# A change to a kernel

A Trainium2 kernel in Tile. Each change is traced through the code before it is run; then its result is given, and at the end why.

## The inputs

From the reference program:

~~~python
D_MODEL = 1024
BATCH = 1
SEQ = 256
DEPTH = 2
N_MIXERS = 2
SB_HEADS = 16
SB_HEAD_DIM = D_MODEL // SB_HEADS
Q_BLOCK = 128
D_RNN = (D_MODEL * 5) // 4
LRU_BLOCKS = 10
LRU_BLOCK_W = D_RNN // LRU_BLOCKS
CONV_W = 4
LRU_C = 8.0
D_FF = ((8 * D_MODEL // 3 + 127) // 128) * 128
N_SUB = 3
MACARON_W = 0.5
EPS = 1e-6
N_SB_LAYERS = (DEPTH + 1) // 2
N_LRU_LAYERS = DEPTH // 2
kernel_name = "hybrid_stickbreak_rglru_macaron_adaln"
_drawn_inputs = setup_inputs
def setup_inputs(seed: int = 0) -> dict:
    key = jax.random.key(seed)
    ks = jax.random.split(key, 24)
    D = D_MODEL
    f32 = jnp.float32
    nrm = lambda k, shape, s: jax.random.normal(k, shape, f32) * s
    x = nrm(ks[0], (BATCH, SEQ, D), 1.0)
    c = nrm(ks[1], (BATCH, D), 1.0)
    mod_w = nrm(ks[2], (DEPTH, D, N_SUB * 3 * D), 0.2 * D ** -0.5)
    mod_b = nrm(ks[3], (DEPTH, N_SUB * 3 * D), 0.05)
    norm_g = 1.0 + nrm(ks[4], (DEPTH, N_SUB, D), 0.02)
    ffn_w_gu = nrm(ks[5], (DEPTH, 2, D, 2 * D_FF), D ** -0.5)
    ffn_w_down = nrm(ks[6], (DEPTH, 2, D_FF, D), D_FF ** -0.5)
    sb_w_qkv = nrm(ks[7], (N_SB_LAYERS, D, 3 * D), D ** -0.5)
    sb_w_o = nrm(ks[8], (N_SB_LAYERS, D, D), D ** -0.5)
    lru_w_in = nrm(ks[9], (N_LRU_LAYERS, D, 2 * D_RNN), D ** -0.5)
    lru_conv_w = nrm(ks[10], (N_LRU_LAYERS, CONV_W, D_RNN), CONV_W ** -0.5)
    lru_conv_b = nrm(ks[11], (N_LRU_LAYERS, D_RNN), 0.02)
    lru_w_r = nrm(ks[12], (N_LRU_LAYERS, LRU_BLOCKS, LRU_BLOCK_W, LRU_BLOCK_W), LRU_BLOCK_W ** -0.5)
    lru_b_r = nrm(ks[13], (N_LRU_LAYERS, D_RNN), 0.1)
    lru_w_i = nrm(ks[14], (N_LRU_LAYERS, LRU_BLOCKS, LRU_BLOCK_W, LRU_BLOCK_W), LRU_BLOCK_W ** -0.5)
    lru_b_i = nrm(ks[15], (N_LRU_LAYERS, D_RNN), 0.1)
    a_c = jax.random.uniform(ks[16], (N_LRU_LAYERS, D_RNN), f32, 0.9, 0.999)
    a0 = a_c ** (1.0 / LRU_C)
    lru_lambda = jnp.log(a0) - jnp.log1p(-a0)
    lru_w_out = nrm(ks[17], (N_LRU_LAYERS, D_RNN, D), D_RNN ** -0.5)
    final_norm_g = 1.0 + nrm(ks[18], (D,), 0.02)
    return {"x": x, "c": c, "mod_w": mod_w, "mod_b": mod_b, "norm_g": norm_g,
            "ffn_w_gu": ffn_w_gu, "ffn_w_down": ffn_w_down,
            "sb_w_qkv": sb_w_qkv, "sb_w_o": sb_w_o,
            "lru_w_in": lru_w_in, "lru_conv_w": lru_conv_w, "lru_conv_b": lru_conv_b,
            "lru_w_r": lru_w_r, "lru_b_r": lru_b_r, "lru_w_i": lru_w_i, "lru_b_i": lru_b_i,
            "lru_lambda": lru_lambda, "lru_w_out": lru_w_out, "final_norm_g": final_norm_g}
def setup_inputs(seed=0):
    import zlib
    import numpy as np
    out = dict(_drawn_inputs(seed))
    spreads = {}
    factors = {'lru_b_r': 8.0, 'lru_b_i': 3.405, 'final_norm_g': 2.909}
    for name, (base, spread) in spreads.items():
        noise = np.random.default_rng([zlib.crc32(name.encode()), seed]).standard_normal(out[name].shape)
        drawn = base * np.exp(spread * noise) if base else spread * noise
        out[name] = __import__('jax').numpy.asarray(drawn.astype(out[name].dtype))
    for name, factor in factors.items():
        out[name] = (out[name] * factor).astype(out[name].dtype)
    return out
~~~

## The kernel

This version passes the check below. Parts that the changes do not touch are left out, as marked.

~~~python
from contextlib import ExitStack
import concourse.bass as bass
import concourse.tile as tile
from concourse import mybir
from concourse._compat import with_exitstack
F32 = mybir.dt.float32
F32R = mybir.dt.float32r
BF16 = mybir.dt.bfloat16
AF = mybir.ActivationFunctionType
ALU = mybir.AluOpType
PSUM = bass.MemoryType.PSUM
P = 128
T = 256
TX = T + 2
D = 1024
KD = D // P
DFF = 2816
NF = DFF // P
DR = 1280
NR = DR // P
NB = NR // 2
S = 384
EPS = 1e-6
NEG = -1e30
LRU_C = 8.0
MAC = 0.5
CH = 2048
HALF = 1024
SQ = 8
NFIRST = 2
LAT0, RATE0, RATE = 950.0, 390.0, 360.0
SMALL = (1, 7)
NA = 2
HXPAD, HKPAD, ARPAD = 112, 16, 176
KICKS = (2, 3, 7, 9, 11, 15, 19)
OFF_NG = 0
OFF_MB = OFF_NG + 6 * KD
OFF_FG = OFF_MB + 2 * 9 * KD
OFF_CW = OFF_FG + KD
OFF_CB = OFF_CW + 4 * NR
OFF_BR = OFF_CB + NR
OFF_BI = OFF_BR + NR
OFF_LAM = OFF_BI + NR
NPAR = OFF_LAM + NR
NP0 = OFF_MB + 3 * KD
TABLES = {
    "silu": "silu_and_others",
    "sqrt": "sqrt_and_others",
    "lnexp": "natural_log_exp_and_others",
    "sig": "sigmoid_and_others",
    "exp": "exp_and_others",
    "gelu": "gelu_apprx_tanh_and_others",
}
TABLE_NS = 1283.0
CELL = P
LOOK, MARGIN = 6, 500.0
class Space:
    def __init__(self, name, cells, view, prev=()):
        self.name, self.cells, self.view, self.prev = name, cells, view, prev
        self.queue, self.head, self.live = [], 0, 0
        self.exclusive = False
        self.last = 0.0
        self.free = [0.0] * cells
    def fit(self, n):
        best = None
        for a in range(self.cells - n + 1):
            part = self.free[a : a + n]
            if None in part:
                continue
            t = max(part)
            if best is None or t < best[0]:
                best = (t, a)
        return best
    def drained(self):
        return self.head == len(self.queue) and self.live == 0
class Buf:
    def __init__(self, space=None, n=1, ap=None, name=""):
        self.space, self.n, self.fixed, self.name = space, n, ap, name
        self.at, self.uses, self.hist, self.all, self.users = None, 0, {}, [], []
    def __call__(self):
        return self.fixed if self.fixed is not None else self.space.view(self.at, self.n)
class Op:
    __slots__ = ("eng", "cost", "fn", "deps", "succ", "left", "ready", "allocs", "bufs", "table", "prio", "nominal",
                 "start", "end", "seq", "soft", "lat")
LAT = {"PE": 230.0, "ACT": 210.0, "DVE": 170.0, "DMA": 3500.0, "POOL": 200.0}
START = {"PE": 1170.0, "DVE": 2840.0, "ACT": 1960.0, "DMA": 1750.0}
SAME = {"PE": 0.0, "ACT": 140.0, "DVE": 60.0, "DMA": 0.0, "POOL": 100.0}
class Program:
    def __init__(self):
        self.ops, self.loads = [], {}
        self.pe = 0.0
    def op(self, eng, cost, fn, r=(), w=(), after=(), table=None, lat=None):
        o = Op()
        o.eng, o.cost, o.fn, o.table, o.lat = eng, cost, fn, table, lat
        o.deps, o.succ, o.allocs, o.seq = {}, [], [], len(self.ops)
        o.nominal = self.pe if eng == "PE" else None
        if eng == "PE":
            self.pe += cost
            self.last_pe = o
        bufs = set()
        for acc, write in ((r, False), (w, True)):
            for b in acc:
                b, part = b if isinstance(b, tuple) else (b, None)
                bufs.add(b)
                if write and b.space is not None and not b.hist:
                    o.allocs.append(b)
                    b.space.queue.append(b)
                parts = list(b.hist) if part is None else [part, None]
                for q in parts:
                    h = b.hist.get(q)
                    if h is None:
                        continue
                    if h[0] is not None:
                        o.deps[h[0]] = True
                    if write:
                        for x in h[1]:
                            o.deps.setdefault(x, False)
                if write:
                    if part is None:
                        b.hist = {None: [o, []]}
                    else:
                        b.hist[part] = [o, []]
                else:
                    b.hist.setdefault(part, [None, []])[1].append(o)
        for x in after:
            o.deps.setdefault(x, False)
        o.deps.pop(o, None)
        for b in bufs:
            b.uses += 1
            b.users.append(o)
            if b.space is not None and b.space.exclusive:
                for x in b.all:
                    if x.eng != eng:
                        o.deps[x] = True
                b.all.append(o)
        o.bufs = bufs
        self.ops.append(o)
        return o
    @staticmethod
    def lag(a, b, data):
        if a.eng == b.eng:
            return SAME[a.eng] if data else 0.0
        return (a.lat or LAT[a.eng]) if data else 100.0
    def schedule(self):
        ops = self.ops
        for o in ops:
            for d, data in o.deps.items():
                d.succ.append((o, data))
        spaces = {b.space for o in ops for b in o.bufs if b.space is not None}
        for o in ops:
            o.soft = []
        for sp in spaces:
            alloc = {b: o for o in ops for b in o.allocs if b.space is sp}
            j, used = 0, 0
            for i, b in enumerate(sp.queue):
                if i:
                    alloc[sp.queue[i - 1]].soft.append((alloc[b], False))
                while j < len(sp.queue) and used + sp.queue[j].n <= sp.cells:
                    used += sp.queue[j].n
                    j += 1
                if j < len(sp.queue):
                    a = alloc[sp.queue[j]]
                    for u in b.users:
                        if u.seq < a.seq:
                            u.soft.append((a, True))
                used -= b.n
        for o in reversed(ops):
            p = o.nominal if o.nominal is not None else self.pe + 1e5
            for s, data in o.succ:
                p = min(p, s.prio - o.cost - self.lag(o, s, data))
            for s, held in o.soft:
                p = min(p, s.prio - (o.cost + 100.0 if held else 0.0))
            o.prio = p
        for o in ops:
            o.left, o.ready = len(o.deps), 0.0
        free = {e: START.get(e, 0.0) for e in LAT}
        cand = {e: [] for e in LAT}
        for o in ops:
            if not o.left:
                cand[o.eng].append(o)
        table = None
        order = []
        busy, gap, loads = 0.0, None, self.loads
        late = 0.0
        queue = {e: sorted((o for o in ops if o.eng == e), key=lambda o: (o.prio, o.seq)) for e in ("ACT", "DVE")}
        head = {e: 0 for e in queue}
        for o in ops:
            o.start = None
        def guess(o, depth):
            t = 0.0
            for d, data in o.deps.items():
                if d.start is not None:
                    t = max(t, d.end + self.lag(d, o, data))
                elif depth == 0:
                    return None
                else:
                    g = guess(d, depth - 1)
                    if g is None:
                        return None
                    t = max(t, max(g, free[d.eng]) + d.cost + self.lag(d, o, data))
            return t
        def wait_for(e, t, o):
            q = queue[e]
            while head[e] < len(q) and q[head[e]].start is not None:
                head[e] += 1
            n, i = 0, head[e]
            slack = o.prio + late - t
            while n < LOOK and i < len(q):
                u = q[i]
                i += 1
                if u.start is not None:
                    continue
                n += 1
                if u is o or u.prio >= o.prio:
                    break
                g = guess(u, 3)
                if g is None or g >= t + o.cost or g <= t:
                    continue
                if u.prio + late - g < o.cost and u.prio + late - g < slack - MARGIN:
                    return g
            return None
        def possible(o):
            t = o.ready
            for b in o.allocs:
                sp = b.space
                if sp.queue[sp.head] is not b:
                    return None
                for q in sp.prev:
                    if not q.drained():
                        return None
                    t = max(t, q.last)
                f = sp.fit(b.n)
                if f is None:
                    return None
                t = max(t, f[0])
            return t
        while len(order) < len(ops):
            best, again = None, False
            for e, c in cand.items():
                ok = []
                for o in c:
                    t = possible(o)
                    if t is not None:
                        ok.append((max(t, free[e]), o))
                if not ok:
                    continue
                t0 = min(t for t, _ in ok) + 60.0
                pick = None
                for t, o in ok:
                    if t > t0:
                        continue
                    p = o.prio
                    if o.table is not None and o.table != table:
                        p += 4000.0
                    if pick is None or (p, o.seq) < pick[:2]:
                        pick = (p, o.seq, t, o)
                if e in queue:
                    g = wait_for(e, pick[2], pick[3])
                    if g is not None:
                        fits = [(o.prio, o.seq, t, o) for t, o in ok
                                if t + o.cost <= g + 100.0 and (o.table is None or o.table == table)]
                        if fits:
                            pick = min(fits, key=lambda v: v[:2])
                        else:
                            free[e] = min(g, pick[2] + 150.0)
                            again = True
                            continue
                if best is None or (pick[2], pick[0]) < best[:2]:
                    best = (pick[2], pick[0], pick[3])
            if best is None and again:
                continue
            if best is None:
                raise RuntimeError("no operation can go on")
            t, _, o = best
            cand[o.eng].remove(o)
            if o.eng == "ACT":
                if t - busy >= TABLE_NS and (gap is None or t - busy > gap[0]):
                    gap = (t - busy, o)
# ... lines 279 to 285 left out
                busy = t + o.cost
            o.start, o.end = t, t + o.cost
            free[o.eng] = o.end
            if o.eng == "PE":
                late = t - o.nominal
            for b in o.allocs:
                sp = b.space
                sp.head += 1
                sp.live += 1
                b.at = sp.fit(b.n)[1]
                for i in range(b.at, b.at + b.n):
                    sp.free[i] = None
            for b in o.bufs:
                b.uses -= 1
                if b.uses == 0 and b.space is not None:
                    sp = b.space
                    sp.live -= 1
                    t = o.end + 120.0 if b.hist else o.end
                    b.rel = max(getattr(b, "rel", 0.0), t)
                    for i in range(b.at, b.at + b.n):
                        sp.free[i] = b.rel
                    sp.last = max(sp.last, b.rel)
                else:
                    b.rel = max(getattr(b, "rel", 0.0), o.end + 120.0)
            for s, data in o.succ:
                s.left -= 1
                s.ready = max(s.ready, o.end + self.lag(o, s, data))
                if not s.left:
                    cand[s.eng].append(s)
            order.append(o)
        return sorted(order, key=lambda o: o.start)
def c_act(n, psum=False, ptr=0):
    return (51.0 if psum else 93.0) + 0.8333 * n + 93.0 * ptr
def c_dve(n):
    return 68.0 + 1.042 * n
def c_mm(n, passes=3):
    return (432.0 if passes == 4 else 114.0 * passes) * max(n, 256) / 256
def c_dma(n, rate=RATE):
    return n * P * 4 / rate + 20.0
@with_exitstack
def trunk(ctx, tc, xT, cb, par, modw, gu0, gu, wdn, qk, wv, wo, win, wri, wout, out):
    nc = tc.nc
    act, dve, pe, pool, sp = nc.scalar, nc.vector, nc.tensor, nc.gpsimd, nc.sync
    ctx.enter_context(tc.manual_schedule())
    pr = Program()
    const = ctx.enter_context(tc.tile_pool(name="const", bufs=1))
    psum = ctx.enter_context(tc.tile_pool(name="ps", bufs=1, space=PSUM))
    def f32(ap):
        return ap.bitcast(F32)
    def ring(name, n, cols, dt=F32, pl=const, pitch=0):
        if pitch:
            whole = pl.tile([P, n * pitch], dt, tag=name, name=name)
            tiles = [whole[:, i * pitch : i * pitch + cols] for i in range(n)]
        else:
            tiles = [pl.tile([P, cols], dt, tag=f"{name}{i}", name=f"{name}{i}") for i in range(n)]
        return Space(name, n, lambda at, _: tiles[at]), tiles
# ... lines 342 to 347 left out
    const.tile([P, HXPAD], F32, tag="pad0", name="pad0")
    hxr, _ = ring("hx", 20, TX, F32R, pitch=320)
    const.tile([P, HKPAD], F32, tag="pad2", name="pad2")
# ... lines 351 to 367 left out
        def view(which):
            def v(at, n):
                enter(k)
                return phase["tiles"][which][:, at * CELL : (at + n) * CELL]
            return v
# ... lines 373 to 376 left out
    def enter(k):
        if phase["now"] == k:
            return
        assert phase["now"] == k - 1
        if phase["stack"] is not None:
            phase["stack"].close()
        st = ExitStack()
        pl = st.enter_context(tc.tile_pool(name=f"ph{k}", bufs=1, reuse_waits="tile"))
        tiles = []
        for n, c, dt in zip("rf", phases[k]["size"], (F32R, F32)):
            tiles.append(pl.tile([P, c * CELL], dt, name=f"arena{n}{k}") if c else None)
        phase.update(tiles=tiles, stack=st, now=k)
    def fixed(name, cols, dt=F32):
        return const.tile([P, cols], dt, tag=name, name=name)
# ... lines 391 to 423 left out
    def col(off, n=1):
        return pars()[:, off : off + n]
# ... lines 426 to 430 left out
    fixed("pad1", ARPAD)
    def dma(dst, src, n, w, after=(), lat=None, rate=RATE):
        return pr.op("DMA", c_dma(n, rate), lambda: sp.dma_start(dst(), src), w=w, after=after, lat=lat)
    def act_dma(dst, src, r, w, lat=2600.0):
        return pr.op("ACT", 60.0, lambda: act.dma_start(dst(), src), r, w, lat=lat)
    def A(o, i, f, n, r, w, table=None, psum=False, ptr=0, after=(), **kw):
        def fn():
            act.activation(o(), i(), f, **{k: (v() if callable(v) else v) for k, v in kw.items()})
        return pr.op("ACT", c_act(n, psum, ptr), fn, r, w, after, table)
    def V(fn, n, r, w, cost=None, ptr=0):
        return pr.op("DVE", cost or c_dve(n) + 62.0 * ptr, fn, r, w)
    def load(src, n, name, chain=None, size=HALF):
        raw = Buf(rawr, name=f"raw_{name}")
# ... lines 444 to 447 left out
        for a in range(0, n, size):
# ... lines 449 to 453 left out
            def fh(h=h, a=a, m=m):
                act.activation(h()[:, :m], raw()[:, a : a + m], AF.Copy)
            def fl(h=h, lo=lo, a=a, m=m):
                dve.tensor_tensor(lo()[:, :m], raw()[:, a : a + m], f32(h()[:, :m]), ALU.subtract)
            pr.op("ACT", c_act(m), fh, [(raw, part)], [h])
            V(fl, m, [(raw, part), h], [lo])
            res.append((h, lo))
        return res
    class Acc:
        def __init__(self, name):
            self.b = Buf(banks, name=name)
            self.started = False
        def group(self, part, o, w, wc, xs, xc, stop, parts=(None,), passes=(0, 1, 2)):
# ... lines 467 to 470 left out
            xh, xl = xs
            def fn():
                seq = ((wh, xh), (wh, xl), (wl, xh))
                for n, i in enumerate(passes):
                    u, v = seq[i]
                    pe.matmul(o(b()), wc(u()), xc(v()), start=start and n == 0, stop=stop and n == len(passes) - 1,
                              skip_group_check=True)
# ... lines 478 to 481 left out
            wr = [(b, part)] + ([(b, "start")] if start else [])
            return pr.op("PE", c_mm(n, len(passes)), fn, rd, wr)
    xs_n = [T]
    def group32(acc, part, o, w, wc, x32, xc, n, stop):
        b = acc.b
        start = not acc.started
        acc.started = True
        wb = w[0] if isinstance(w, tuple) else w
        pr.op("PE", c_mm(n, 4), lambda: pe.matmul(o(b()), wc(wb()), xc(x32()), start=start, stop=stop, skip_group_check=True),
              [w, x32] + ([] if start else [(b, "start")]), [(b, part)] + ([(b, "start")] if start else []))
    def group(acc, part, o, w, wc, xs, xc, n, stop, parts=(None,)):
        xs_n[0] = n
        return acc.group(part, o, w, wc, xs, xc, stop, parts)
    def mod_tile(l, s, w, t, after=(), lat=None, rate=RATE, raw=None):
        m = mraw[l, s, w]
        raw = raw or Buf(modr)
        load_ = dma(raw, modw[l, (s * 3 + w) * KD + t], D, [raw], after, lat, rate)
        def fn():
            dve.scalar_tensor_tensor(raw(), raw(), 1.0, cact(), ALU.mult, ALU.mult, accum_out=m()[:, t : t + 1])
        V(fn, D, [raw, cact], [raw, (m, t)])
        return load_
    def mod_final(l, s, w, t0=0, n=KD):
# ... lines 504 to 521 left out
    def add_square(gen, d):
        if d == 0:
            q = ssq[gen] = Buf(ssqr)
            A(q, x[d], AF.Square, T, [x[d]], [q])
            return
        q = Buf(sqr)
        A(q, x[d], AF.Square, T, [x[d]], [q])
        a = ssq[gen]
        if gen == "end" and d >= KD - 2:
            ssq[gen] = (a if isinstance(a, tuple) else (a,)) + (q,)
        else:
            V(lambda: dve.tensor_tensor(a(), a(), q(), ALU.add), T, [q, a], [a])
    def rstd(gen):
        qs = ssq.pop(gen)
        qs = qs if isinstance(qs, tuple) else (qs,)
        b = Buf(banks)
        for i, q in enumerate(qs):
            pr.op("PE", c_mm(T, 4), lambda i=i, q=q: pe.matmul(b()[:, :T], ones, q(), start=i == 0, stop=i == len(qs) - 1),
                  [q] + [b] * (i > 0), [b])
        r = Buf(rmsr)
        o = Buf(rstr)
        A(r, lambda: b()[:, :T], AF.Ln, T, [b], [r], table="lnexp", psum=True, ptr=1, bias=eps_t, scale=1.0 / D)
        A(o, r, AF.Exp, T, [r], [o], table="lnexp", scale=-0.5)
        return o
    def scaled(gen, d):
        gs, sh = mfin[gen + (1,)], mfin[gen + (0,)]
        hi, lo = Buf(hxr), Buf(hxr)
        gcur.setdefault(gen, []).append((hi, lo))
        c = slice(d, d + 1)
        shc = lambda: sh()[:, c].to_broadcast([P, 2])
        A(lambda: hi()[:, T:], shc, AF.Copy, 2, [(sh, d)], [(hi, 1)])
        V(lambda: dve.tensor_tensor(lo()[:, T:], shc(), f32(hi()[:, T:]), ALU.subtract), 2, [(sh, d), (hi, 1)], [(lo, 1)])
        A(lambda: hi()[:, :T], x[d], AF.Copy, T, [x[d], (gs, d)], [(hi, 0)], ptr=1, scale=lambda: gs()[:, c])
        V(lambda: dve.scalar_tensor_tensor(lo()[:, :T], x[d](), gs()[:, c], f32(hi()[:, :T]), ALU.mult, ALU.subtract), T,
          [x[d], (gs, d), (hi, 0)], [(lo, 0)], ptr=1)
    def norm_chunk(gen, d, q, plain=None):
        gs, sh = mfin[gen + (1,)], mfin[gen + (0,)]
        hp, hi, lo = Buf(hpr), Buf(hxr), Buf(hxr)
        hcur.setdefault(gen, []).append((hi, lo))
        c = slice(d, d + 1)
        V(lambda: dve.scalar_tensor_tensor(hp(), x[d](), gs()[:, c], q(), ALU.mult, ALU.mult), T, [x[d], (gs, d), q], [hp], ptr=1)
        if plain is not None:
            A(plain, hp, AF.Identity, T, [hp, (sh, d)], [plain], ptr=1, bias=lambda: sh()[:, c])
        A(lambda: hi()[:, :T], hp, AF.Identity, T, [hp, (sh, d)], [hi], ptr=1, bias=lambda: sh()[:, c])
        V(lambda: dve.scalar_tensor_tensor(lo()[:, :T], hp(), sh()[:, c], f32(hi()[:, :T]), ALU.add, ALU.subtract), T,
          [hp, (sh, d), hi], [lo], ptr=1)
    def norm(gen, q):
        for d in range(KD):
            norm_chunk(gen, d, q)
        other_copy(gen)
    def other_copy(gen, k=0):
        hi, lo = hcur[gen][k]
        h2, l2 = hkick[gen] = Buf(hkr), Buf(hkr)
        A(h2, lambda: f32(hi()[:, :T]), AF.Copy, T, [hi], [h2])
        V(lambda: dve.tensor_copy(l2(), f32(lo()[:, :T])), T, [lo], [l2])
# ... lines 577 to 582 left out
        def step(d, k):
            acc, j = place[d]
            y, yc = ys(k)
            o = lambda b: b[:, j * T : (j + 1) * T]
            if k < 2 * n32:
                c0 = (k % 2) * D + d * P
                group32(acc, j, o, ws[k], lambda u: u[:, c0 : c0 + P], y, lambda v: v[:, yc], T, False)
            else:
                group(acc, j, o, ws[k], lambda u: u[:, d * P : (d + 1) * P], y, lambda v: v[:, yc], T, k == 2 * n - 1)
        def residual(d):
            finish(gate, nxt, d, *place[d])
# ... lines 594 to 616 left out
    def finish(gate, nxt, d, acc, j):
        def fn():
            dve.scalar_tensor_tensor(x[d](), acc.b()[:, j * T : (j + 1) * T], gate()[:, d : d + 1], x[d](), ALU.mult,
                                     ALU.add)
        V(fn, T, [(acc.b, j), (gate, d), x[d]], [x[d]], ptr=1)
        add_square(nxt, d)
        if nxt != "end":
            scaled(nxt, d)
        else:
            A(x[d], x[d], AF.Copy, T, [x[d], pars], [x[d]], ptr=1, scale=lambda: col(OFF_FG + d))
# ... lines 627 to 640 left out
    def up(acc, ws, gen, kick=False, k0=0):
        first = NA if gen == (0, 0) else 0
        ks = [first] + [k for k in range(k0, KD) if k != first]
        for n, k in enumerate(ks):
            for g in range(2):
                i, c0 = (k - k0) // 4, (k - k0) % 4 * 256 + g * P
                h = hkick[gen] if kick and n == 0 else hcur[gen][k]
                group(acc, (g, 0), lambda b, g=g: b[:, g * T : (g + 1) * T], ws[i],
                      lambda u, c0=c0: u[:, c0 : c0 + P], h, lambda v: v[:, :T], T, n == len(ks) - 1)
    def kick_op(acc, j):
        b = acc.b
        pr.op("PE", 130.0, lambda: pe.matmul(b()[:, j * T : j * T + 64], zero, ident[:, :64], start=False, stop=False,
                                             skip_group_check=True), [(b, "start")], [(b, j)])
    def up_first(gen, ws, scale=(1.0, 1.0)):
# ... lines 655 to 665 left out
        def evict(i, g):
            b, t, c = accs[i][g].b, Buf(tr), Buf(bcr)
            V(lambda: dve.tensor_scalar(c()[:, :1], b()[:, T : T + 1], scale[g], None, ALU.mult), 1, [b], [c])
            V(lambda: dve.scalar_tensor_tensor(t(), b()[:, :T], scale[g], q(), ALU.mult, ALU.mult), T, [b, q], [t])
            return t, c, lambda: c()[:, :1]
# ... lines 671 to 673 left out
    def swiglu_tile(acc, y, old=None):
        b = acc.b
        sg, a = Buf(sgr), Buf(ar)
        if old is None:
            A(sg, lambda: b()[:, :T], AF.Silu, T, [(b, (0, 0))], [sg], table="silu", psum=True)
            V(lambda: dve.tensor_tensor(a(), b()[:, T:], sg(), ALU.mult), T, [(b, (1, 0)), sg], [a])
        else:
            p = old
            V(lambda: dve.tensor_tensor(p(), b(), p(), ALU.add), 2 * T, [(b, (0, 0)), (b, (1, 0)), old], [old])
            A(sg, lambda: p()[:, :T], AF.Silu, T, [old], [sg], table="silu")
            V(lambda: dve.tensor_tensor(a(), p()[:, T:], sg(), ALU.mult), T, [old, sg], [a])
        split(y, a, T)
    def split(y, a, n):
        A(y[0], a, AF.Copy, n, [a], [y[0]])
        V(lambda: dve.tensor_tensor(y[1](), a(), f32(y[0]()), ALU.subtract), n, [a, y[0]], [y[1]])
    def ffn(l, s, nxt, hook):
        j = 2 * l + (s == 2)
        R, F = new_phase(2 * NF * 2, 4 * SQ if j == 0 else 0)
        ys = []
        def tile_out():
            ys.append((Buf(R, 2), Buf(R, 2)))
            return ys[-1]
        if j == 0:
# ... lines 697 to 703 left out
            def early(k, w):
                if k == KD:
                    return
                last[:] = [mod_tile(0, 0, w, k, last, LAT0, RATE0, Buf(F, 8) if k < 2 else None)]
                m, f = mraw[0, 0, w], mfin[0, 0, w]
                mc, fc = lambda: m()[:, k : k + 1], lambda: f()[:, k : k + 1]
                if w == 0:
                    A(fc, mc, AF.Identity, 1, [(m, k), (pars, 0)], [(f, k)], ptr=1, bias=lambda: col(OFF_MB + k))
                else:
                    A(fc, mc, AF.Identity, 1, [(m, k), (pars, 0), base], [(f, k)], ptr=2, bias=lambda: base()[:, k : k + 1],
                      scale=lambda: col(OFF_NG + k))
# ... lines 715 to 731 left out
            def tiles(accs, k, ws, size, stop):
                for f in range(SQ):
                    for g in range(2):
                        i, c0 = divmod((f * 2 + g) * P, size)
                        group(accs[f], (g, 0), lambda b, g=g: b[:, g * T : (g + 1) * T], ws[i],
                              lambda u, c0=c0: u[:, c0 : c0 + P], hcur[0, 0][k], lambda v: v[:, :T], T, stop)
            def weights(src, k, rows):
                size = HALF // 2 if k in SMALL else HALF
                done = [0]
                def chain(dst, s, n, w):
                    chained(dst, s, n, w)
                    done[0] += n
                    if rows and done[0] % HALF == 0:
                        early(k + 1, 2 - done[0] // HALF)
                return load(src, CH, f"gu0_{k}", chain, size), size
# ... lines 747 to 775 left out
            def first_out(g, gr, gc, u, ur, uc):
                sg, a = Buf(sgr), Buf(ar)
                A(sg, g, AF.Silu, T, [g, gr], [sg], table="silu", ptr=1, bias=gc)
                V(lambda: dve.scalar_tensor_tensor(a(), u(), uc(), sg(), ALU.add, ALU.mult), T, [u, ur, sg], [a], ptr=1)
                split(tile_out(), a, T)
# ... lines 781 to 792 left out
    def attention(l, s, nxt, hook):
        R, F = new_phase(88, 24)
        A(lam, lambda: col(OFF_LAM, NR), AF.Abs, NR, [pars], [lam], after=[pr.last_pe])
        A(lam, lam, AF.Exp, NR, [lam], [lam], table="lnexp", scale=-1.0)
        A(lam, lam, AF.Ln, NR, [lam], [lam], table="lnexp", bias=1.0)
# ... lines 798 to 802 left out
        def v_load(fp):
            vs[fp] = (Acc(f"v{fp}"), load(wv[fp], CH, f"v{fp}"))
        def v_mm(fp, tb):
            acc, w = vs[fp]
            for k in range(KD):
# ... lines 808 to 812 left out
                acc.started = True
                def fn(start=start, k=k, hh=hh, hl=hl, wh=wh, wl=wl, c0=c0, b=b):
                    o = b()[:, tb * T : (tb + 1) * T]
                    for n, (u, v) in enumerate(((hh, wh), (hh, wl), (hl, wh))):
                        pe.matmul(o, u()[:, tb * P : (tb + 1) * P], v()[:, c0 : c0 + 256], start=start and n == 0,
                                  stop=k == KD - 1 and n == 2, skip_group_check=True)
                pr.op("PE", c_mm(T), fn, [wh, wl, hh, hl] + ([] if start else [(b, "start")]),
                      [(b, tb)] + ([(b, "start")] if start else []))
        def v_out(fp):
            acc, _ = vs[fp]
            b = acc.b
            y = Buf(R, 4, name=f"vh{fp}"), Buf(R, 4, name=f"vl{fp}")
            rd = [(b, 0), (b, 1)]
            A(y[0], b, AF.Copy, 512, rd, [y[0]], psum=True)
            V(lambda: dve.tensor_tensor(y[1](), b(), f32(y[0]()), ALU.subtract), 512, rd + [y[0]], [y[1]])
            vs[fp] = y
        def q_load(f):
            return load(qk[f], CH, f"qk{f}")
# ... lines 831 to 835 left out
                def put(g, t, rd, c):
                    cols = slice(g * T, (g + 1) * T)
                    A(lambda: y[0]()[:, cols], t, AF.Identity, T, [t, rd], [(y[0], g)], ptr=1, bias=c)
                    V(lambda: dve.scalar_tensor_tensor(y[1]()[:, cols], t(), c(), f32(y[0]()[:, cols]), ALU.add,
                                                       ALU.subtract), T, [t, rd, (y[0], g)], [(y[1], g)])
# ... lines 841 to 845 left out
            def put2(g, scale):
                b, rd = acc.b, (acc.b, (g, 0))
                cols = slice(g * T, (g + 1) * T)
                A(lambda: y[0]()[:, cols], lambda: b()[:, cols], AF.Copy, T, [rd], [(y[0], g)], psum=True, scale=scale)
                V(lambda: dve.scalar_tensor_tensor(y[1]()[:, cols], b()[:, cols], scale, f32(y[0]()[:, cols]), ALU.mult,
                                                   ALU.subtract), T, [rd, (y[0], g)], [(y[1], g)])
# ... lines 852 to 854 left out
        BL = (slice(0, T), slice(T, S))
        def blk(ap, i):
            return ap.rearrange("p (e s) -> p e s", e=2)[:, :, BL[i]]
        def hd(ap, e):
            return ap[:, e * S : (e + 1) * S]
        def scores(f):
# ... lines 861 to 863 left out
            def masked(e):
                b = zs[f][e]
                def fn():
                    diag = b().rearrange("p (e t) -> p e t", e=2)[:, :, :P]
                    pe.matmul(diag, ident, mask.rearrange("p (e t) -> p e t", e=2), start=True, stop=False,
                              skip_group_check=True)
                pr.op("PE", c_mm(T, 1), fn, [], [b])
            zb = zs[f]
            def products():
                for i, (kc, qc) in enumerate(((slice(T, T + P), slice(0, T)), (slice(T + P, 2 * T), slice(P, T)))):
                    for n, (v, w) in enumerate(((qh, qh), (qh, ql), (ql, qh))):
                        for e in range(2):
                            rows = slice(e * 64, (e + 1) * 64)
                            pe.matmul(zb[e]()[:, BL[i]], v()[rows, kc], w()[rows, qc], start=False,
                                      stop=i == 1 and n == 2, skip_group_check=True)
            for e in range(2):
                masked(e)
            pr.op("PE", 730.0, products, [qh, ql], list(zb))
            for e in range(2):
                A(lambda e=e: hd(u(), e), lambda b=zs[f][e]: b()[:, :S], AF.Abs, S, [zs[f][e]], [(u, e)], psum=True)
# ... lines 884 to 890 left out
        def sums(f):
            sp_ = ws_.pop(f)
            w = Buf(F, 6, name=f"w{f}")
            def head(e):
                b = zs[f][e]
                def fn():
                    for q in sp_:
                        pe.matmul(b()[:, :S], ntri, hd(q(), e), start=False, stop=False, skip_group_check=True)
                    for j, q in enumerate(sp_):
                        pe.matmul(b()[:, P:T], none_, hd(q(), e)[:, T:], start=False, stop=j == 1, skip_group_check=True)
                pr.op("PE", c_mm(S, 2) + c_mm(P, 2), fn, list(sp_), [b])
                A(lambda: hd(w(), e), lambda: b()[:, :S], AF.Exp, S, [b], [(w, e)], table="lnexp", psum=True)
            for e in range(2):
                head(e)
            zs.pop(f)
            y = os_[f] = Buf(R, 6, name=f"wh{f}"), Buf(R, 6, name=f"wl{f}")
            split(y, w, W2)
        def values(f):
            wh, wl = os_.pop(f)
            vh, vl = vs[f // 2]
            b = Buf(banks)
            def fn():
                for tb in range(2):
                    vc = slice(tb * T + (f % 2) * P, tb * T + (f % 2 + 1) * P)
                    o = b() if tb == 0 else b().rearrange("p (e t) -> p e t", e=2)[:, :, P:]
                    for i, (u, v) in enumerate(((vh, wh), (vh, wl), (vl, wh))):
                        pe.matmul(o, u()[:, vc], blk(v(), tb), start=tb == 0 and i == 0, stop=i == 2,
                                  skip_group_check=True)
            pr.op("PE", c_mm(512) + c_mm(T), fn, [vh, vl, wh, wl], [b])
            oh, ol = os_[f] = Buf(R, 2, name=f"oh{f}"), Buf(R, 2, name=f"ol{f}")
            for e in range(2):
                rows = slice(e * 64, (e + 1) * 64)
                bi = lambda e=e, rows=rows: b()[rows, e * T : (e + 1) * T]
                A(lambda rows=rows: oh()[rows, :], bi, AF.Copy, T, [b], [(oh, e)], psum=True)
                V(lambda rows=rows, bi=bi: dve.tensor_tensor(ol()[rows, :], bi(), f32(oh()[rows, :]), ALU.subtract), T,
                  [b, (oh, e)], [(ol, e)])
        def v_proj(fp):
            v_load(fp)
            for tb in range(2):
                v_mm(fp, tb)
            v_out(fp)
        for f in range(8):
            hook(f)
            q_proj(f)
            if f >= 2:
                values(f - 2)
            if f in (0, 1, 3, 5):
                v_proj((f + 1) // 2)
            if f >= 1:
                sums(f - 1)
            scores(f)
        def tail(c):
            if c == 0:
                values(6)
                sums(7)
            if c == 1:
                values(7)
        down(l, s, nxt, [wo[:, 2 * c : 2 * c + 2, :].rearrange("p k d -> p (k d)") for c in range(4)],
             lambda k: (os_[k], slice(0, T)), 2, lambda c: hook(8 + c), tail, kicks=(1,))
    def rglru(l, s, nxt):
        N32 = 1
        R, F = new_phase(8 * (NB - N32), 86)
        xc, rr, th, gt, sig, wg, firsts = {}, {}, {}, {}, [], {}, []
        def of(t, n):
            return t[n // 2], n % 2, slice((n % 2) * T, (n % 2 + 1) * T)
        def conv(n, evict):
            xb = Buf(xbr)
            evict(n % 2, xb)
            if n % 2 == 0:
                xc[n // 2] = Buf(F, 4)
            c, e, cs = of(xc, n)
            V(lambda: dve.tensor_scalar(c()[:, cs], xb()[:, 1 : 1 + T], col(OFF_CW + n), col(OFF_CB + n), ALU.mult,
                                        ALU.add), T, [xb, pars], [(c, e)], ptr=2)
            for tap in range(1, 4):
                V(lambda tap=tap: dve.scalar_tensor_tensor(c()[:, cs], xb()[:, 1 + tap : 1 + tap + T],
                                                           col(OFF_CW + tap * NR + n), c()[:, cs], ALU.mult, ALU.add), T,
                  [xb, pars, (c, e)], [(c, e)], ptr=1)
        def gates(n):
            acc = Acc(f"ri{n}")
            if n % 4 == 0:
                m = min(4, NR - n)
                w = wg[n // 4] = Buf(modr)
                dma(lambda: w()[:, : m * 256], wri[:, n : n + m].rearrange("p n c -> p (n c)"), m * 256, [w])
            w = wg[n // 4]
            c, e, cs = of(xc, n)
            if e == 0:
                rr[n // 2], th[n // 2] = Buf(F, 4), Buf(F, 4)
            r, t = rr[n // 2], th[n // 2]
            for g in range(2):
                c0 = (n % 4) * 256 + g * P
                b, start = acc.b, g == 0
                pr.op("PE", c_mm(T, 4), lambda g=g, c0=c0, start=start: pe.matmul(
                    b()[:, g * T : (g + 1) * T], w()[:, c0 : c0 + P], c()[:, cs], start=start, stop=True,
                    skip_group_check=True), [w, (c, e)] + ([] if start else [(b, "start")]),
                    [(b, g)] + ([(b, "start")] if start else []))
            i = Buf(sgr)
            sig.append(A(lambda: r()[:, cs], lambda: b()[:, :T], AF.Sigmoid, T, [(b, 0), pars], [(r, e)], table="sig",
                         psum=True, ptr=1, bias=lambda: col(OFF_BR + n)))
            sig.append(A(i, lambda: b()[:, T:], AF.Sigmoid, T, [(b, 1), pars], [i], table="sig", psum=True, ptr=1,
                         bias=lambda: col(OFF_BI + n)))
            sig.append(A(lambda: t()[:, cs], lambda: r()[:, cs], AF.Tanh, T, [(r, e), psp], [(t, e)], table="sig", ptr=1,
                         scale=lambda: psp()[:, n : n + 1]))
            V(lambda: dve.tensor_tensor(c()[:, cs], c()[:, cs], i(), ALU.mult), T, [(c, e), i], [(c, e)])
        def xb_proj(n2):
            if n2 == 0:
                firsts.append(up_first((l, s), [load(win[1, i], CH, f"xb{i}") for i in range(NFIRST)]))
            if n2 < NFIRST:
                ts = next(firsts[0])
                def evict(e, xb):
                    t, rd, c = ts[e]
                    A(lambda: xb()[:, 4:], t, AF.Identity, T, [t, rd], [xb], ptr=1, bias=c)
            else:
                acc = Acc(f"xb{n2}")
                up(acc, load(win[1, n2], CH, f"xb{n2}"), (l, s), True)
                def evict(e, xb):
                    A(lambda: xb()[:, 4:], lambda: acc.b()[:, e * T : (e + 1) * T], AF.Copy, T, [(acc.b, (e, 0))], [xb],
                      psum=True)
            for e in range(2):
                conv(2 * n2 + e, evict)
        def gate_proj(n2):
            acc = Acc(f"gt{n2}")
            up(acc, load(win[0, n2], CH, f"gt{n2}"), (l, s), True)
            b = acc.b
            g = gt[n2] = Buf(F, 4)
            A(g, b, AF.Copy, 2 * T, [(b, (0, 0)), (b, (1, 0))], [g], psum=True)
        for n2 in range(NB):
            xb_proj(n2)
            if n2 >= 2:
                gates(2 * n2 - 4)
                gates(2 * n2 - 3)
        gate_proj(0)
        for n in range(6, NR):
            gates(n)
        exps, sqs, ys = [], [], []
        def decay(n2):
            r, t, q = rr[n2], th[n2], Buf(F, 4)
            for e in range(2):
                n, cs = 2 * n2 + e, slice(e * T, (e + 1) * T)
                exps.append(A(lambda cs=cs: r()[:, cs], lambda cs=cs: r()[:, cs], AF.Exp, T, [(r, e), nsp], [(r, e)],
                              table="exp", ptr=1, scale=lambda n=n: nsp()[:, n : n + 1], after=sig))
            A(q, r, AF.Square, 2 * T, [(r, 0), (r, 1)], [q])
            tt = [(t, 0), (t, 1)]
            V(lambda: dve.scalar_tensor_tensor(t(), q(), 1.0, t(), ALU.add, ALU.mult), 2 * T, [q] + tt, tt)
        def scan(n2):
            r, t, c = rr[n2], th[n2], xc[n2]
            tt, cc = [(t, 0), (t, 1)], [(c, 0), (c, 1)]
            sqs.append(A(t, t, AF.Sqrt, 2 * T, tt, tt, table="sqrt", after=exps))
            V(lambda: dve.tensor_tensor(c(), c(), t(), ALU.mult), 2 * T, cc + tt, cc)
            for e in range(2):
                cs = slice(e * T, (e + 1) * T)
                V(lambda cs=cs: dve.tensor_tensor_scan(t()[:, cs], r()[:, cs], c()[:, cs], 0.0, ALU.mult, ALU.add), T,
                  [(c, e), (r, e)], [(t, e)])
        def output(n2):
            g, t = gt[n2], th[n2]
            A(g, g, AF.Gelu_apprx_tanh, 2 * T, [g], [g], table="gelu", after=sqs)
            tt = [(t, 0), (t, 1)]
            V(lambda: dve.tensor_tensor(t(), t(), g(), ALU.mult), 2 * T, tt + [g], tt)
            if n2 < N32:
                y = t
            else:
                y = Buf(R, 4), Buf(R, 4)
                A(y[0], t, AF.Copy, 2 * T, tt, [y[0]])
                V(lambda: dve.tensor_tensor(y[1](), t(), f32(y[0]()), ALU.subtract), 2 * T, tt + [y[0]], [y[1]])
            for e in range(2):
                ys.append((y, slice(e * T, (e + 1) * T)))
        for n2 in range(NB):
            decay(n2)
        for n2 in range(NB):
            scan(n2)
        for n2 in range(1, NB):
            gate_proj(n2)
        for n2 in range(NB):
            output(n2)
        down(l, s, nxt, [wout[:, 2 * c : 2 * c + 2, :].rearrange("p k d -> p (k d)") for c in range(NB)],
             lambda k: ys[k], 2, n32=N32, kicks=(N32,))
    def final():
        q = rstd("end")
        def put(d0, n, eng, queue):
            o = xall[:, d0 * T : (d0 + n) * T].rearrange("p (d t) -> p d t", d=n)
            xs = x[d0 : d0 + n]
            def scale():
                (dve if eng == "DVE" else pool).tensor_tensor(o, o, q().unsqueeze(1).to_broadcast([P, n, T]), ALU.mult)
            pr.op(eng, c_dve(n * T) if eng == "DVE" else 150.0 + 2.2 * n * T, scale, xs + [q], xs)
            if queue == "SP":
                pr.op("DMA", c_dma(n * T), lambda: sp.dma_start(out[:, d0 : d0 + n, :], o), xs, [])
            else:
                act_dma(lambda: out[:, d0 : d0 + n, :], o, xs, [])
        for d0, n, eng, queue in ((0, 1, "DVE", "SP"), (2, 2, "POOL", "ACT"), (1, 1, "DVE", "ACT"), (4, 1, "DVE", "SP"),
                                  (5, 1, "DVE", "ACT"), (6, 1, "DVE", "SP"), (7, 1, "DVE", "ACT")):
            put(d0, n, eng, queue)
    last = []
    def chained(dst, src, n, w):
        last[:] = [dma(dst, src, n, w, last, LAT0, RATE0)]
    def busy(n):
        b = Buf(banks)
        for _ in range(n):
            pr.op("PE", 430.0, lambda: [pe.matmul(b()[:, :T], zero, mask, start=True, stop=True) for _ in range(2)], [], [b], [pr.last_pe])
    def first_loads():
        c, b = Buf(modr), [Buf(banks), Buf(banks)]
        act_dma(lambda: pars()[:, :NP0], par[:, :NP0], [], [(pars, 0)])
        last[:] = [pr.op("DMA", 450.0, lambda: sp.dma_start(c()[:1, :], cb), [], [c], last, lat=LAT0 - 440.0)]
        for h in range(2):
            cs = slice(h * 512, (h + 1) * 512)
            pr.op("PE", 4 * 427.0, lambda h=h, cs=cs: pe.matmul(b[h]()[:, :], ones[:1, :], c()[:1, cs], start=True, stop=True),
                  [c], [b[h]])
            A(lambda cs=cs: cact()[:, cs], b[h], AF.Silu, 512, [b[h]], [(cact, h)], table="silu", psum=True)
        def square(d, q, eng):
            if eng == "ACT":
                A(q, x[d], AF.Square, T, [x[d]], [q])
            else:
                V(lambda: dve.tensor_tensor(q(), x[d](), x[d](), ALU.mult), T, [x[d]], [q])
        def add(a, b):
            V(lambda: dve.tensor_tensor(a(), a(), b(), ALU.add), T, [a, b], [a])
        total = []
        for d in range(0, KD, 4):
            o = xall[:, d * T : (d + 4) * T].rearrange("p (d t) -> p d t", d=4)
            chained(lambda o=o: o, xT[:, d : d + 4, :], 4 * T, x[d : d + 4])
            t, q, u, v = Buf(ssqr), Buf(hpr), Buf(sqr), Buf(sqr)
            for i, (z, eng) in enumerate(((t, "DVE"), (q, "ACT"), (u, "ACT"), (v, "DVE" if d else "ACT"))):
                square(d + i, z, eng)
                if i:
                    add(t, z)
            total.append(t)
        ssq[0, 0] = tuple(total)
    first_loads()
    parts = [(0, 0, 2), (0, 1, 1), (0, 1, 0), (0, 1, 2), (0, 2, 1), (0, 2, 0), (0, 2, 2)]
    parts += [(1, i, w) for i in range(3) for w in (1, 0, 2)]
    steps = [parts[:3], parts[3:4], parts[4:5], parts[5:6], parts[6:9], parts[9:12]] + [[p] for p in parts[12:]]
    todo = [(key, t) for step in steps for t0 in (range(0, KD, 4) if len(step) > 1 else (0,)) for key in step
            for t in range(t0, t0 + (4 if len(step) > 1 else KD))]
    rate = {0: (1.0, SQ, 42), 1: (1.5, 0, 9), 2: (1.3, 0, 32), 3: (1.3, 0, 32)}
    due = {0: 24, 1: 48, 2: 72, 3: len(todo)}
    def hook(ph):
        r, lo, hi = rate[ph]
        done = [0.0]
        def fn(pos):
            if pos < lo:
                return
            done[0] += r * (pos - done[1] if len(done) > 1 else 1)
            done[1:] = [pos]
            while todo and (done[0] >= 1.0 or (pos >= hi and len(parts) * KD - len(todo) < due[ph])):
                done[0] -= 1.0
                key, t = todo.pop(0)
                mod_tile(*key, t, after=[pr.last_pe])
                if t % 4 == 3:
                    mod_final(*key, t - 3, 4)
        return fn
    ffn(0, 0, (0, 1), hook(0))
    attention(0, 1, (0, 2), hook(1))
    ffn(0, 2, (1, 0), hook(2))
    ffn(1, 0, (1, 1), hook(3))
    rglru(1, 1, (1, 2))
    assert not todo
    ffn(1, 2, "end", lambda f: None)
    final()
    order = pr.schedule()
    import sys
    [print("PLAN", o.eng, round(o.start), round(o.end), o.seq, file=sys.stderr) for o in order]
    for o in order:
        for t in pr.loads.get(o, []):
            act.preload_act_table_set(TABLES[t])
        o.fn()
    phase["stack"].close()
def _layout(i):
    import numpy as np
    def cols(v):
        return np.asarray(v).reshape(-1, P).T
    c = np.ascontiguousarray
    a = {}
    a["xT"] = c(i["x"].reshape(T, KD, P).transpose(2, 1, 0))
    a["cb"] = c(i["c"].reshape(1, D))
    a["par"] = c(np.concatenate(
        [cols(i[n]) for n in ("norm_g", "mod_b", "final_norm_g", "lru_conv_w", "lru_conv_b", "lru_b_r", "lru_b_i",
                              "lru_lambda")], axis=1))
    a["modw"] = c(i["mod_w"].transpose(0, 2, 1)).reshape(2, 9 * KD, P, D)
    gu = i["ffn_w_gu"].reshape(4, KD, P, 2, NF, P)
    first = gu[0].transpose(0, 1, 3, 2, 4)
    a["gu0"] = np.concatenate([first[:, :, :SQ], first[:NA, :, SQ : 2 * SQ]]).reshape(KD + NA, P, SQ * 2 * P)
    a["gu"] = c(gu.transpose(0, 4, 2, 1, 3, 5)).reshape(4, NF, P, CH)
    a["wdn"] = c(i["ffn_w_down"].reshape(4, NF, P, KD, P).transpose(0, 2, 3, 1, 4)).reshape(4, P, NF * D)
    w = i["sb_w_qkv"].reshape(KD, P, 3, 8, P)
    a["qk"] = c(w[:, :, :2].transpose(3, 1, 0, 2, 4)).reshape(8, P, CH)
    a["wv"] = c(w[:, :, 2].reshape(KD, P, 4, 2 * P).transpose(2, 1, 0, 3)).reshape(4, P, CH)
    a["wo"] = c(i["sb_w_o"].reshape(KD, P, D).transpose(1, 0, 2))
    w = i["lru_w_in"].reshape(KD, P, 2, NR // 2, 2 * P)
    a["win"] = c(w.transpose(2, 3, 1, 0, 4)).reshape(2, NR // 2, P, CH)
    w = np.stack([i["lru_w_r"].reshape(NR, P, P), i["lru_w_i"].reshape(NR, P, P)], axis=1)
    a["wri"] = c(w.transpose(2, 0, 1, 3)).reshape(P, NR, 2 * P)
    a["wout"] = c(i["lru_w_out"].reshape(NR, P, D).transpose(1, 0, 2))
    return a
_INS = ["xT", "cb", "par", "modw", "gu0", "gu", "wdn", "qk", "wv", "wo", "win", "wri", "wout"]
def kernel(**inputs):
    import numpy as np
    import concourse.bacc as bacc
    from concourse.bass_utils import run_bass_kernel_spmd
    laid = _layout({k: np.asarray(v) for k, v in inputs.items()})
    nc = bacc.Bacc("TRN2", target_bir_lowering=False, num_devices=1, dynamic_dma_scratch_size=2048)
    arrays, args = {}, []
    for name in _INS:
        a = laid[name]
        arrays[f"in_{name}"] = a
        args.append(nc.dram_tensor(f"in_{name}", a.shape, mybir.dt.from_np(a.dtype), kind="ExternalInput").ap())
    args.append(nc.dram_tensor("out_0", (P, KD, T), F32, kind="ExternalOutput").ap())
    with tile.TileContext(nc) as tc:
        trunk(tc, *args)
    r = run_bass_kernel_spmd(nc, [arrays], core_ids=[0])
    o = r.results[0]["out_0"]
    return np.ascontiguousarray(o.transpose(2, 1, 0)).reshape(1, T, D)
~~~

## The check

Each version is built for the chip and then run in the instruction-level simulator with its race detector on. The run must end, and the outputs must be finite and agree with the reference within bounds. A version can fail by a data race, a semaphore race, a deadlock, NaN or inf, wrong values, a read of memory that it has not written, or a refusal by the build. The simulator fills memory that was never written with NaN and refuses most reads of bytes that still belong to an earlier tile. Tile gives a tile its slot at its first write; tiles of one tag take their slots in the order in which the code first writes them, while other ready work may be reordered; a deadlock over slots is found when the kernel is built.

## Change 1, to the kernel above

~~~diff
--- before.py
+++ after.py
@@ -83,7 +83,7 @@
     __slots__ = ("eng", "cost", "fn", "deps", "succ", "left", "ready", "allocs", "bufs", "table", "prio", "nominal",
                  "start", "end", "seq", "soft", "lat")
 LAT = {"PE": 230.0, "ACT": 210.0, "DVE": 170.0, "DMA": 3500.0, "POOL": 200.0}
-START = {"PE": 1170.0, "DVE": 2840.0, "ACT": 1960.0, "DMA": 1750.0}
+START = {"PE": 1170.0, "DVE": 2840.0, "ACT": 1960.0, "DMA": 2800.0}
 SAME = {"PE": 0.0, "ACT": 140.0, "DVE": 60.0, "DMA": 0.0, "POOL": 100.0}
 class Program:
     def __init__(self):
@@ -1088,7 +1088,7 @@
     def first_loads():
         c, b = Buf(modr), [Buf(banks), Buf(banks)]
         act_dma(lambda: pars()[:, :NP0], par[:, :NP0], [], [(pars, 0)])
-        last[:] = [pr.op("DMA", 450.0, lambda: sp.dma_start(c()[:1, :], cb), [], [c], last, lat=LAT0 - 440.0)]
+        last[:] = [pr.op("DMA", 450.0, lambda: sp.dma_start(c()[:1, :], cb), [], [c], last, lat=LAT0 - 1490.0)]
         for h in range(2):
             cs = slice(h * 512, (h + 1) * 512)
             pr.op("PE", 4 * 427.0, lambda h=h, cs=cs: pe.matmul(b[h]()[:, :], ones[:1, :], c()[:1, cs], start=True, stop=True),
@@ -1145,7 +1145,7 @@
     final()
     order = pr.schedule()
     import sys
-    [print("PLAN", o.eng, round(o.start), round(o.end), o.seq, file=sys.stderr) for o in order]
+    [print("PLAN", o.eng, round(o.start), round(o.end), o.seq, o.fn.__code__.co_firstlineno,  file=sys.stderr) for o in order]
     for o in order:
         for t in pr.loads.get(o, []):
             act.preload_act_table_set(TABLES[t])
~~~

### Trace

1. The hunks in order.
 - `START["DMA"]` goes from 1750.0 to 2800.0. It is a model number in the list scheduler; it touches no buffer itself.
 - In `first_loads`, the `lat` of the DMA of `cb` into `c()[:1, :]` goes from `LAT0 - 440.0` = 510 to `LAT0 - 1490.0` = -540. Only the model's latency changes; buffer `c` (a `modr` slot) and the source stay.
 - The PLAN print adds `o.fn.__code__.co_firstlineno`, evaluated for every op.

2. The print hunk. Does every `o.fn` have `__code__`? The printed `pr.op` calls pass a lambda or a nested `def` (`fn`, `fh`, `fl`, `masked`, `products`, `scale`). `V` passes `fn`, a lambda in each printed use; `A` passes its own nested `fn`. No `functools.partial` or bound method is seen in printed code. Parts of down, ffn, load, mod_final, q_proj, scores, up_first and v_mm are left out; the visible calls there use lambdas too. `o.fn` is kept in `__slots__`. The print goes to stderr and emits no instruction.

3. START. `free = {e: START.get(e, 0.0) for e in LAT}`: the first DMA-engine op now starts at 2800 rather than 1750. That first op is the `cb` DMA: start 2800, end 3250, against 1750 and 2200.

4. The negative latency. `lag` returns `(a.lat or LAT[a.eng]) if data else 100.0`. Is -540 treated as absent? It is nonzero, hence truthy, so -540 is used. The consumer on PE (`ones[:1,:]` by `c()[:1, cs]`) gets `s.ready = max(s.ready, o.end + lag)` = 3250 - 540 = 2710. Before: 2200 + 510 = 2710. So the modelled time of the data's arrival is the same. The DMA chain shifts: the following `chained` load depends on `last` through `after`, a non-data edge of the same engine, lag 0, so it starts at 3250 or later instead of 2200.

5. Can a consumer now precede its producer in emission? `return sorted(order, key=lambda o: o.start)`. The matmul's start could be as early as 2710, since PE START is 1170, while the DMA's start is 2800. Within the loop the DMA is popped first, as the matmul is a candidate only once `left` is 0. The matmul then gets t = max(possible, free[PE]). `possible` gives `o.ready` = 2710, with `b[h]` banks free at 0.0. `free[PE]` is 1170 unless an earlier PE op ran.

6. Which PE ops run before? `busy` has `[pr.last_pe]` in `after`, and its calls are not printed; `first_loads` is called first among the printed calls and has no earlier PE op. `Buf(banks)` allocation follows queue order, and `b[0]` is its first user in the printed order. In this part PE has no other op with satisfied dependencies before `c`: other products need weights loaded by later DMAs. The bank-queue rule also holds later allocations behind. So the first matmul starts at 2710, before the DMA's start of 2800.

7. The final sort then places the matmul before the DMA in `order`. Sort is by start: matmul 2710, DMA 2800. The emission loop `for o in order: ... o.fn()` runs the matmul first. Its `fn` calls `c()`, which is `space.view(b.at, n)`; `b.at` was set while scheduling, so no Python failure arises.

8. What does the builder see? The matmul reads `c()[:1, 0:512]` of a `modr` slot at its first use, before any instruction has written it in program order. Tracking of read-after-write follows the order of the traced instructions, under `manual_schedule`. The matmul therefore gets no wait on the DMA; the DMA comes later as a write after a read. The `modr` tile has no earlier writer: `first_loads` comes first and `c` is the first printed `Buf(modr)`. The definition of `modr` lies in left-out lines, so whether its memory is some fresh tile cannot be seen, but no printed op writes it earlier. The second matmul, h=1, starts at 2710 + 1708 = 4418, after 2800, so it is emitted after the DMA and waits.

9. Does the earlier version avoid this? There the DMA started at 1750 and the matmul at 2710: order right. All other lat values are positive: `LAT0` 950, 2600, 3500, so start of consumer is after start of producer elsewhere. In other engines SAME is at least 0. Only this pair inverts.

10. How does it show? The first use of a tile without a written slot is a read: Tile gives a slot at the first write, so a read of a tile never written may be refused while building, or the simulator reads never-written bytes, NaN by its fill. Both are a read of unwritten memory; NaN in `cact` would follow if the read were allowed. The Trainium skill does not say which detector speaks first.

11. Weighing. The inversion is set by the printed numbers: 2710 against 2800, certain on the model, unless an unseen PE op (left-out lines) occupies PE past 2800 first. The first fault met is the matmul on bytes that no instruction has written. A NaN later or a race with the DMA's write are weaker candidates. The forecast is a failure by a read of unwritten memory.

Verdict before the run: it reads memory that it has not written, or goes out of bounds (chance of passing: 6 in 100).

### Result

The version read memory that it had not written, or went out of bounds.

~~~text
RuntimeError: Attempt to read data for sbuf tensor rawm0_74 (id: 9) accessed memory that's uninitialized
~~~

## Trying a fix

Steps 5 to 8 found it: `rawm0_74` is likely the `modr` slot of `c`, read by the matmul at 2710 ahead of its DMA at 2800. The -540 set it off. As long as `order` is sorted by start, a repair must keep consumers from starting before producers; flooring `s.ready` at `o.start` covers every edge.

~~~diff
--- before.py
+++ after.py
@@ -310,5 +310,5 @@
             for s, data in o.succ:
                 s.left -= 1
-                s.ready = max(s.ready, o.end + self.lag(o, s, data))
+                s.ready = max(s.ready, o.start, o.end + self.lag(o, s, data))
                 if not s.left:
                     cand[s.eng].append(s)
~~~

The first matmul becomes ready at 2800, level with its DMA. The DMA is appended to `order` first and the sort is stable, so the write is emitted before the read and the wait is derived. Every other printed lag is at least 0, so no edge but those from this DMA to the two matmuls changes directly. The risk is the shifted schedule: the model moves later DMAs and this matmul, and a fault in left-out slot code could surface. That seems small. Chance of passing: 88 in 100.

The patched version passed the check.

The run confirms that `START["DMA"]` at 2800.0 and the -540 `lat` can stay (the patched version was not run on a chip). The patch cures the fault at readiness: the matmul waits for the load. It gives up the modelled arrival at 2710, now 2800; `guess` and `prio` still use the bare lag. A `lat` of `LAT0 - 1400.0` would give 2800 too, for this DMA alone (not run).

## Why change 1 failed

The rule comes from the code: `manual_schedule` plus `sorted(order, key=lambda o: o.start)` make emission order program order, so a consumer's planned start must not precede its producer's. Before the change a positive `lat` kept this order; nothing in the planner enforced it.

A chip would likely be harmed: by the code the matmul is traced first, so nothing makes it wait for the load, and the first half of `cact` would come from stale SBUF (not run); the second matmul is traced after the load and waits for it.

The trace in hindsight. Steps 4, 5, 7 and 8 decided it, and their numbers recount.

One reason in step 6 is false: "other products need weights loaded by later DMAs". `masked` in `scores` is a PE op with an empty read list, so it needs no load; what holds it back, its bank likely coming from the same space, is the queue head test `sp.queue[sp.head] is not b`. Step 2's claim that `V` gets "a lambda in each printed use" is false as well: `load` passes the nested def `fl`, and `mod_tile` and `finish` pass a nested `fn`; these have `__code__` too, so its conclusion stands. The same step lists `masked` among what `pr.op` is passed, but `masked` is only called and hands over its own nested `fn`; and it says that the visible calls in the cut functions use lambdas, where `load`, `scores` and `v_mm` pass nested defs.

The first result settles step 10's doubt in favour of the uninitialized read. The patched version passed with the plan print kept, which bears out step 2's conclusion. Step 8's view that `modr` has no earlier writer rested on left-out lines; the message, which calls a tensor that is likely of this ring uninitialized, agrees.

To carry over. When a scheduler that sorts by planned start has its start times or latencies retuned, recompute each producer's start against its consumer's ready time, and check that no latency becomes so negative that the consumer sorts first.
